# A change to a kernel

A Trainium2 kernel in Tile. Each change is traced through the code before it is run; then its result is given, and at the end why.

## The inputs

From the reference program:

~~~python
D_MODEL = 1024
BATCH = 1
SEQ = 256
DEPTH = 2
PLE_DIM = 256
ROPE_THETA = 500000.0
NORM_EPS = 1e-6
Q_BLOCK = 128
DA_HEADS = 4
DA_DQK = 64
DA_DV = 2 * DA_DQK
DA_ROT = DA_DQK // 4
SSD_HEADS = 8
SSD_HEADDIM = 64
SSD_DINNER = SSD_HEADS * SSD_HEADDIM
SSD_GROUPS = 2
SSD_DSTATE = 128
SSD_CONV = 4
SSD_CHUNK = 128
SSD_CONV_DIM = SSD_DINNER + 2 * SSD_GROUPS * SSD_DSTATE
GLA_HEADS = 4
GLA_DK = 64
GLA_DV = 128
GLA_GATE_RANK = 16
GLA_GATE_NORMALIZER = 16.0
GLA_CHUNK = 64
DA_WIDTH = DA_HEADS * DA_DV
GLA_WIDTH = GLA_HEADS * GLA_DV
MIX_WIDTH = DA_WIDTH + SSD_DINNER + GLA_WIDTH
D_FF = -(-8 * D_MODEL // (3 * 256)) * 256
IN_SIZES = (
    DA_HEADS * 2 * DA_DQK,
    DA_HEADS * 2 * DA_DQK,
    DA_WIDTH,
    SSD_DINNER,
    SSD_CONV_DIM,
    SSD_HEADS,
    GLA_HEADS * GLA_DK,
    GLA_HEADS * GLA_DK,
    GLA_WIDTH,
    GLA_WIDTH,
    GLA_GATE_RANK,
)
IN_COLS = sum(IN_SIZES)
IN_SPLITS = tuple(int(v) for v in np.cumsum(IN_SIZES)[:-1])
DEPTH_2 = 4
def setup_inputs(seed=0):
    out = dict(first_inputs(seed))
    for name, value in second_inputs(seed + 1).items():
        if name != "x":
            out[name + "_2"] = value
    return out
def setup_inputs(seed=0):
    import zlib
    import numpy as np
    out = dict(_drawn_inputs(seed))
    spreads = {}
    factors = {'da_q_norm': 5.793,
     'da_k_norm': 5.641,
     'da_lambda_q1': 4.074,
     'da_lambda_k2': 3.647,
     'da_sub_norm': 5.756,
     'ssd_conv_b': 2.928,
     'ssd_norm': 4.26,
     'gla_b_gate': 8.0,
     'gla_norm': 7.303,
     'ffn_norm': 3.312,
     'norm_gain_2': 7.431,
     'moba_qk_gain_2': 8.0,
     'swa_qk_gain_2': 8.0,
     'swa_sinks_2': 200.0}
    for name, (base, spread) in spreads.items():
        noise = np.random.default_rng([zlib.crc32(name.encode()), seed]).standard_normal(out[name].shape)
        drawn = base * np.exp(spread * noise) if base else spread * noise
        out[name] = __import__('jax').numpy.asarray(drawn.astype(out[name].dtype))
    for name, factor in factors.items():
        out[name] = (out[name] * factor).astype(out[name].dtype)
    return out
~~~

## The kernel

This version passes the check below. Parts that the changes do not touch are left out, as marked.

~~~python
# ... lines 1 to 5 stand in the diff
from concourse import mybir
from concourse._compat import with_exitstack
F32 = mybir.dt.float32
F32R = mybir.dt.float32r
BF16 = mybir.dt.bfloat16
I32 = mybir.dt.int32
AF = mybir.ActivationFunctionType
OP = mybir.AluOpType
AX = mybir.AxisListType
PSUM = bass.MemoryType.PSUM
S = 256
D = 1024
FF = 2816
TW = 2048
# ... lines 20 to 23 left out
KINDS = ("sb", "moba", "swa", "sb")
KIND_J = (0, 0, 0, 1)
# ... lines 26 to 32 left out
    for mp in range(FF // 256):
# ... lines 34 to 43 left out
def out_tiles(key, src, i, nk, rows=None):
    out = []
    for half in range(2):
# ... lines 47 to 53 left out
def tile_specs():
    sp = []
    for i in range(2):
        key = f"a{i}"
# ... lines 58 to 70 left out
    for i in range(4):
        key, kind, j = f"b{i}", KINDS[i], KIND_J[i]
# ... lines 73 to 139 left out
def pack(inp):
    inp = {k: np.asarray(v) for k, v in inp.items()}
    specs = tile_specs()
    ws = np.empty((len(specs), 128, TW), np.float32)
    for n, (_, src, i, blocks) in enumerate(specs):
# ... lines 145 to 150 left out
    ada = np.ascontiguousarray(
# ... lines 152 to 155 left out
    def col(key, v):
        o, n = COLS[key]
        cols[:, o:o + n] = np.asarray(v).reshape(n, 128).T
# ... lines 159 to 192 left out
class Net:
    def __init__(self, ctx, tc, A):
        self.tc, self.nc, self.A = tc, tc.nc, A
        nc = self.nc
        self.const = ctx.enter_context(tc.tile_pool(name="const", bufs=1))
        self.raw = ctx.enter_context(tc.tile_pool(name="raw", bufs=3))
        self.spl = ctx.enter_context(tc.tile_pool(name="spl", bufs=4))
        self.araw = ctx.enter_context(tc.tile_pool(name="araw", bufs=2))
        self.act = ctx.enter_context(tc.tile_pool(name="act", bufs=1))
        self.wk = ctx.enter_context(tc.tile_pool(name="wk", bufs=2))
        self.ps = {k: ctx.enter_context(tc.tile_pool(name=k, bufs=n, space=PSUM))
                   for k, n in (("st", 1), ("mm", 3), ("sp", 3), ("pt", 1))}
        self.tid = {k: n for n, (k, _, _, _) in enumerate(tile_specs())}
# ... lines 206 to 211 left out
            nc.sync.dma_start(self.x[m], A["xt"][:, 2 * m:2 * m + 2, :])
        nc.sync.dma_start(self.cols, A["cols"])
        nc.sync.dma_start(self.cf, A["cf"])
# ... lines 215 to 220 stand in the diff
        self.load_rows(self.r2, 2 * NROW1)
    def col(self, key, j=0, n=1):
        o, w = COLS[key]
        return self.cols[:, o + j:o + j + n]
# ... lines 225 to 227 left out
    def row(self, key, j=0, n=None):
        o, w = ROWS[key]
        t, o = (self.r2, o - 2 * NROW1) if o >= 2 * NROW1 else (self.r1, o % NROW1)
        return t[:, o + j:o + j + (w if n is None else n)]
    def slot(self, shape, name, tags, dtype=F32):
        n = self.turn.get(name, 0)
        self.turn[name] = n + 1
        return self.act.tile(shape, dtype, tag=tags[n % len(tags)], name=name)
    def c(self, key):
        o, w = CF[key]
        return self.cf[:, o:o + w]
    def b(self, key):
        o, w = CB[key]
        return self.cb[:, o:o + w]
    def t(self, shape, name, dtype=F32, bufs=None, pool=None):
        kw = {} if bufs is None else {"bufs": bufs}
# ... lines 244 to 250 stand in the diff
        parts = []
        for h in range(2):
            wh = self.spl.tile([128, TW // 2], F32R, tag="wh", name="wh")
            wl = self.spl.tile([128, TW // 2], F32R, tag="wl", name="wl")
            src = raw[:, h * (TW // 2):(h + 1) * (TW // 2)]
            if dve:
                nc.vector.tensor_copy(wh, src)
            else:
# ... lines 259 to 264 stand in the diff
        return get
    def mm3(self, out, a, b, start, stop, **kw):
# ... lines 267 to 273 stand in the diff
    def rsqrt(self, ss, n, mean, name):
        v = self.nc.vector
        w = self.t([128, 4, n], name, bufs=2)
        m, h, y, q = w[:, 0], w[:, 1], w[:, 2], w[:, 3]
        v.tensor_scalar(m, ss, mean, EPS, op0=OP.mult, op1=OP.add)
        v.tensor_scalar(y.bitcast(I32), m.bitcast(I32), -0.5, 1597463007.0, op0=OP.mult, op1=OP.add)
        v.tensor_scalar(h, m, -0.5, None, op0=OP.mult)
        for _ in range(3):
            if n <= 2:
# ... lines 283 to 285 left out
                for c in cs:
                    v.scalar_tensor_tensor(y[:, c], q[:, c], 1.5, y[:, c], op0=OP.add, op1=OP.mult)
            else:
                v.tensor_tensor(q, y, y, op=OP.mult)
                v.tensor_tensor(q, q, h, op=OP.mult)
                v.scalar_tensor_tensor(y, q, 1.5, y, op0=OP.add, op1=OP.mult)
        return y
    def stat(self, m, c):
        nc = self.nc
        if m == 0 and c == 0:
            self.ss = self.bank("st")
        sq = self.t([128, S], "sqc", bufs=2)
        nc.scalar.activation(sq, self.x[m][:, c], AF.Square)
        for t in range(2):
# ... lines 300 to 312 stand in the diff
            lo = self.t([128, 2, S], f"al{m}", F32R, pool=self.act)
            out += [(hi[:, c], lo[:, c]) for c in range(2)]
        later = []
        for k, (hi, lo) in enumerate(out):
            if k % 2 == 0:
                pair = self.slot([128, 2, S], "ntmp", ("hh10", "hl10", "hh9", "hl9"))
            tmp = pair[:, k % 2]
            nc.vector.scalar_tensor_tensor(tmp, self.x[k // 2][:, k % 2], gain[:, k:k + 1], rb, op0=OP.mult, op1=OP.mult)
            if shift is None:
                nc.scalar.activation(hi, tmp, AF.Copy)
            else:
                nc.scalar.activation(hi, tmp, AF.Identity, bias=shift[:, k:k + 1])
            later.append((hi, lo, tmp, k))
        for hi, lo, tmp, k in later:
            if shift is None:
                nc.vector.tensor_sub(lo, tmp, hi.bitcast(F32))
# ... lines 329 to 337 stand in the diff
            hi = self.t([128, 2, S], f"ah{m}", F32R, pool=self.act)
            lo = self.t([128, 2, S], f"al{m}", F32R, pool=self.act)
# ... lines 340 to 346 stand in the diff
            k = 2 * m + c
            if gate is None:
                nc.vector.tensor_add(x[:, c], x[:, c], ps[:, c])
# ... lines 350 to 395 stand in the diff
            hs += [(hi[:, c], lo[:, c]) for c in range(2)]
# ... lines 397 to 413 stand in the diff
        c = self.A["c"]
        nc.gpsimd.dma_start(self.ca, bass.AP(tensor=c.tensor, offset=c.offset, ap=[[0, 128], [1, D]]))
        nc.scalar.activation(self.ca, self.ca, AF.Silu)
        self.mods = [self.const.tile([128, 48], F32, name=f"mod{i}") for i in range(4)]
        self.ada_n = 0
    def ada_step(self, n=1):
        nc = self.nc
        for _ in range(n):
            i, j = divmod(self.ada_n, 48)
            if i == 4:
                return
            self.ada_n += 1
            raw = self.araw.tile([128, D], F32, tag="araw", name="araw")
            nc.sync.dma_start(raw, self.A["ada"][48 * i + j])
            with self.tc.issue_after(self.last):
                nc.vector.scalar_tensor_tensor(raw, raw, 1.0, self.ca, op0=OP.mult, op1=OP.mult,
                                               accum_out=self.mods[i][:, j:j + 1])
    def ada(self, i):
        nc = self.nc
        self.ada_step(max(0, 48 * (i + 1) - self.ada_n))
        mod = self.mods[i]
        nc.vector.tensor_add(mod, mod, self.col(("ada_b", i), 0, 48))
        res = {}
        for n, nm in enumerate(("sh1", "sc1", "g1", "sh2", "sc2", "g2")):
            res[nm] = mod[:, 8 * n:8 * n + 8]
        for h, nm in enumerate(("sc1", "sc2")):
            g = self.t([128, 8], f"gain{i}{h}", pool=self.const)
            nc.vector.scalar_tensor_tensor(g, res[nm], 1.0, self.col(("norm_gain", i, h), 0, 8),
                                           op0=OP.add, op1=OP.mult)
            res[nm] = g
        return res
    def qzero(self):
        self.qz = []
        for j in range(2):
            q = self.const.tile([128, 2, 2, S], F32, name=f"qz{j}")
# ... lines 449 to 457 stand in the diff
    def av(self, yp, c, s, v, j, a):
        mm = self.nc.tensor.matmul
        o = yp[64 * s:64 * s + 64, c]
        mm(o, v[:, 0, j * 64:j * 64 + 64], a[:, 0:256], start=True, stop=False, skip_group_check=True)
        mm(o[:, 128:256], v[:, 1, j * 64:j * 64 + 64], a[:, 256:384], start=False, stop=True, skip_group_check=True)
    def put_y(self, g, ps):
        hi = self.t([128, 2, S], f"hh{g}", F32R, pool=self.act)
# ... lines 465 to 506 stand in the diff
        ident, mask = self.b("ident"), self.b("mlt")
        yp = self.c2(self.bank("st"))
        for c in range(2):
            for s in range(2):
                zp = self.bank("sp")
                z0, z1, z = zp[:, 0:256], zp[:, 256:384], zp[:, 0:384]
                kw = dict(skip_group_check=True)
                mm(z0, kt[:, c, 0:128], q[:, c, s], start=True, stop=False, **kw)
                mm(z1, kt[:, c, 128:256], q[:, c, s, 128:256], start=False, stop=False, **kw)
                mm(z0[:, 0:128], ident, mask, start=False, stop=False, **kw)
                mm(z1, ident, mask, start=False, stop=True, **kw)
                e = self.t([128, 384], "sbe", bufs=4)
                nc.scalar.activation(e, z, AF.Abs)
                nc.scalar.activation(e, e, AF.Exp, scale=-1.0)
                nc.scalar.activation(e, e, AF.Ln, bias=1.0)
                sp = e
                nc.vector.scalar_tensor_tensor(sp, z, 0.0, e, op0=OP.max, op1=OP.add)
# ... lines 524 to 530 left out
    def rot_tables(self, key, name):
# ... lines 532 to 536 left out
        for n in range(2):
            g1 = self.row((name,), 64 * n, 32)[:, None, :].to_broadcast([128, 2, 32])
            g2 = self.row((name,), 64 * n + 32, 32)[:, None, :].to_broadcast([128, 2, 32])
            nc.vector.tensor_mul(ta[:, n, :, 0:32], cos, g1)
            nc.vector.tensor_mul(ta[:, n, :, 32:64], cos, g2)
            nc.vector.scalar_tensor_tensor(tb[:, n, :, 0:32], sin, -1.0, g2, op0=OP.mult, op1=OP.mult)
            nc.vector.tensor_mul(tb[:, n, :, 32:64], sin, g1)
        return ta, tb
    def head_stats(self, ps, ss, n):
# ... lines 546 to 565 stand in the diff
            tmp = self.slot(shape, "rx", ("hh6", "hl6"))
            rr = r[:, n * w:(n + 1) * w][:, :, None].to_broadcast([128, w, 64])
            nf = nt.rearrange("p t h d -> p (t h) d")
            v.tensor_mul(nf, nf, rr)
            ta, tb = (x[:, which][:, :, None, :] for x in tabs)
            half = [128, 2, nh, 32]
            v.tensor_mul(o, nt, ta.to_broadcast(shape))
            v.tensor_mul(tmp[:, :, :, 0:32], nt[:, :, :, 32:64], tb[:, :, :, 0:32].to_broadcast(half))
            v.tensor_mul(tmp[:, :, :, 32:64], nt[:, :, :, 0:32], tb[:, :, :, 32:64].to_broadcast(half))
            v.tensor_add(o, o, tmp)
            out.append(o)
        return out
    def flip(self, o, npair):
        ps = self.bank("pt")
        pv = ps[:, 0:npair * 256].rearrange("p (c s) -> p c s", s=S)
        for t in range(2):
            for c in range(npair):
                self.nc.tensor.transpose(pv[:, c, t * 128:(t + 1) * 128],
                                         o[:, t, 2 * c:2 * c + 2].rearrange("p h d -> p (h d)"), self.c("ident"))
        return pv
    def soft_heads(self, g, q, kt, v, own_kv, sinks=None):
        nc, mm = self.nc, self.nc.tensor.matmul
        ident, mask = self.b("ident"), self.b("mqk")
        kw = dict(skip_group_check=True)
        yp = self.c2(self.bank("st"))
        for c in range(2):
            for s in range(2):
# ... lines 593 to 607 left out
                else:
                    sink, nsink = sinks
                    nc.vector.scalar_tensor_tensor(nm, mx, -0.125, nsink[:, hd:hd + 1].to_broadcast([128, 2]),
                                                   op0=OP.mult, op1=OP.min)
                e = self.t([128, 384], "sbe", bufs=4)
                nc.scalar.activation(e[:, 0:128], sp[:, 0:128], AF.Exp, scale=0.125, bias=nm[:, 0:1],
                                     accum_out=sm[:, 0:1])
                nc.scalar.activation(e[:, 128:384], sp[:, 128:384], AF.Exp, scale=0.125, bias=nm[:, 1:2],
                                     accum_out=sm[:, 1:2])
                if sinks is not None:
                    es = self.t([128, 2], "ses", bufs=4)
                    nc.scalar.activation(es, nm, AF.Exp, bias=sink[:, hd:hd + 1])
# ... lines 620 to 624 left out
                pt = self.bank("pt")
                for n in range(3):
                    nc.tensor.transpose(pt[:, 128 * n:128 * n + 128], p[:, 128 * n:128 * n + 128], self.c("ident"))
                a = self.t([128, 384], "att", bufs=3)
# ... lines 629 to 643 stand in the diff
        def flip(x):
            o, v = x
            q = self.put_q(self.flip(o[0], 2), 2)
            kt = self.slot([128, 2, S], "kt", ("hh7", "hl7"))
# ... lines 648 to 682 stand in the diff
        nc.gpsimd.dma_start(w, self.A["pos"])
        pf = self.const.tile([128, 2], F32, name="posf")
# ... lines 685 to 690 left out
        c2 = float(np.float32(round((2 * math.pi - c1) * 2 ** 19) / 2 ** 19))
        c3 = 2 * math.pi - c1 - c2
        big = 12582912.0
        for s in (16384.0, 1.0):
            v.tensor_scalar(k, ang, 1.0 / (2 * math.pi * s), big, op0=OP.mult, op1=OP.add)
            v.tensor_scalar(k, k, big, None, op0=OP.subtract)
            for cc in (c1, c2, c3):
                v.scalar_tensor_tensor(ang, k, -cc * s, ang, op0=OP.mult, op1=OP.add)
        v.tensor_scalar(ang, ang, -3.1415925, 3.1415925, op0=OP.max, op1=OP.min)
        nc.scalar.activation(k, ang, AF.Abs)
        v.tensor_scalar(k, k, -1.0, math.pi / 2, op0=OP.mult, op1=OP.add)
        nc.scalar.activation(self.sinp, ang, AF.Sin)
        nc.scalar.activation(self.cosp, k, AF.Sin)
    def tm512(self, key, a):
        ps = [self.bank() for _ in range(2)]
        for h in range(2):
            wt = self.w(*key, h)
# ... lines 708 to 717 left out
    def put_chunks(self, m, cs, ts, ps, gain=None):
        nc = self.nc
        hi, lo = (x[:, cs, ts] for x in self.y_pair(m))
# ... lines 721 to 742 left out
        nc.scalar.activation(e, e, AF.Exp, scale=-1.0)
        nc.scalar.activation(e, e, AF.Ln, bias=1.0)
        return e
    def ssd(self, i, xc, zs, sm):
        nc, v, mm = self.nc, self.nc.vector, self.nc.tensor.matmul
        ident = self.c("ident")
        kw = dict(skip_group_check=True)
# ... lines 750 to 779 left out
        pb = self.bank("sp")
# ... lines 781 to 792 left out
        for t in range(2):
            ts = slice(t * 128, (t + 1) * 128)
            py = self.bank("st")
            for g in range(2):
# ... lines 797 to 799 left out
                md = self.t([128, 4, 128], "sg", bufs=3)
# ... lines 801 to 829 left out
            gain = self.row(("ssd_norm", i))
# ... lines 831 to 833 left out
            pt = self.bank("pt")
# ... lines 835 to 882 left out
    def da_flip(self, o, hp):
        pv = self.bank("sp").rearrange("p (c s) -> p c s", c=2)
# ... lines 885 to 890 left out
    def da_heads(self, hp, q, kt, vv, nlam, gsub):
        nc, v, mm = self.nc, self.nc.vector, self.nc.tensor.matmul
        ident, mask = self.b("ident"), self.b("mqk")
        kw = dict(skip_group_check=True)
        yp = self.bank("st").rearrange("p (t h d) -> p t h d", t=2, h=2)
        for c in range(2):
# ... lines 897 to 899 left out
            for s in range(2):
# ... lines 901 to 905 left out
                two = slice(2 * s, 2 * s + 2)
# ... lines 907 to 920 left out
            pt = self.bank("pt")
            for n in range(3):
                nc.tensor.transpose(pt[:, 128 * n:128 * n + 128], d[:, 128 * n:128 * n + 128], self.c("ident"))
# ... lines 924 to 937 left out
        pt = self.c2(self.bank("pt"))
        for t in range(2):
            for c in range(2):
                nc.tensor.transpose(pt[:, c, t * 128:(t + 1) * 128], y[:, 2 * t + c], self.c("ident"))
        self.put_chunks(hp, slice(0, 2), slice(0, S), pt, gsub)
    def gla_gates(self, i, sm):
        nc, v, mm = self.nc, self.nc.vector, self.nc.tensor.matmul
# ... lines 945 to 947 left out
        for t in range(2):
            mm(pl[0:16, 128 * t:128 * t + 128], sm[:, t, 8:24], self.c("ident"), start=True, stop=True,
               skip_group_check=True)
        lr = self.t([16, S], "lrt", bufs=1)
        nc.scalar.activation(lr, pl[0:16, 0:256], AF.Copy)
        pg = self.c2(self.bank("sp"))
# ... lines 954 to 961 left out
        nc.scalar.activation(l, l, AF.Exp, scale=-1.0)
        nc.scalar.activation(l, l, AF.Ln, bias=1.0)
# ... lines 964 to 968 left out
    def gla(self, i, pq, pk, cum, vv, gs):
        nc, v, mm = self.nc, self.nc.vector, self.nc.tensor.matmul
        kw = dict(skip_group_check=True)
        ident = self.c("ident")
# ... lines 973 to 977 left out
        nc.scalar.activation(e, cum, AF.Exp, scale=1.0 / 16)
        v.scalar_tensor_tensor(qd, pq, 0.125, e, op0=OP.mult, op1=OP.mult)
# ... lines 980 to 983 left out
        nc.scalar.activation(ki, cum, AF.Exp, scale=-1.0 / 16)
        v.tensor_mul(ki, pk, ki)
        last = c4(cum)[:, :, 63:64]
        dec = self.t([128, 8, 1], "gdec", bufs=1)
        nc.scalar.activation(dec, last, AF.Exp, scale=1.0 / 16)
        v.tensor_sub(c4(ke), last.to_broadcast([128, 8, 64]), c4(cum))
        nc.scalar.activation(ke, ke, AF.Exp, scale=1.0 / 16)
# ... lines 991 to 995 left out
        kt = self.slot([128, 2, S], "gkt", ("hl10",))
# ... lines 997 to 1015 left out
        for t in range(2):
# ... lines 1017 to 1033 left out
            v.tensor_reduce(ss, sq, axis=AX.X, op=OP.add)
            r = self.rsqrt(ss, 4, 1.0 / 128, "nr4")
            y = self.t([128, 4, 128], "sg", bufs=3)
# ... lines 1037 to 1039 left out
            pt = self.bank("pt").rearrange("p (c s) -> p c s", c=4)
            for h in range(4):
                nc.tensor.transpose(pt[:, h], y[:, h], ident)
            for m in range(2):
                self.put_chunks(4 + m, slice(0, 2), ts, pt[:, 2 * m:2 * m + 2], self.col(("gla_norm", i)))
    def first_setup(self):
        nc = self.nc
        self.angles()
        self.gst = []
        for j in range(6):
# ... lines 1050 to 1072 stand in the diff
        sw = self.t([128, 192], "smw", bufs=1)
        nc.gpsimd.dma_start(sw, self.A["wsm"][i].rearrange("p k c -> p (k c)"))
        sh, sl = (self.t([128, 192], n, F32R, bufs=1) for n in ("smh", "sml"))
# ... lines 1076 to 1081 left out
        self.tm(psm, lambda o, n: (sh[:, o:o + n], sl[:, o:o + n]), a, 24)
# ... lines 1083 to 1085 left out
        for nm in ("z", "gg"):
            ps = self.tm512((key, nm), a)
            for t in range(2):
                o = self.t([128, 512], f"fb{nm}{t}", bufs=1)
                nc.scalar.activation(o, ps[t], AF.Silu)
                gates.append(o)
        pk = self.pin_exp()
# ... lines 1093 to 1101 left out
        pq, pkk = self.c2(self.bank()), self.c2(self.bank())
# ... lines 1103 to 1111 left out
        ok = self.da_rotate(self.tm512((key, "k"), a), 1, (ta, tb))
        kts = []
        for hp in range(2):
            kt = self.slot([128, 2, S], "dkt", ("hl6", "hl7"))
            v.tensor_copy(kt, self.da_flip(ok, hp))
            kts.append(kt)
        pv = self.tm512((key, "v"), a)
# ... lines 1119 to 1125 left out
    def ple_p(self, i, key):
        nc = self.nc
        p = self.t([128, 2, S], "sq", bufs=1)
        nc.gpsimd.dma_start(p, self.A["pt"][i])
        ph, pl = (self.t([128, 2, S], n, F32R, bufs=1) for n in ("gv0", "gv1"))
        self.split(ph, pl, p)
        wt = self.w(key, "pp")
        self.pps = []
        for m in range(4):
            ps = self.c2(self.bank("mm" if m % 2 else "sp"))
            for kk in range(2):
                for c in range(2):
                    self.mm3(ps[:, c], wt(kk * 1024 + 256 * m + 128 * c, 128), (ph[:, kk], pl[:, kk]),
                             start=(kk == 0 and c == 0), stop=(kk == 1), skip_group_check=True)
            o = self.t([128, 2, S], ("fbz0", "fbz1", "fbgg0", "fbgg1")[m], bufs=1)
            nc.scalar.activation(o, ps, AF.Copy)
            self.pps.append(o)
# ... lines 1143 to 1165 stand in the diff
        n.block2(i)
    for m in range(4):
        tc.nc.sync.dma_start(out[:, 2 * m:2 * m + 2], n.x[m])
def kernel(**inputs):
    import concourse.bacc as bacc
    from concourse.bass_utils import run_bass_kernel_spmd
# ... lines 1172 to 1174 left out
    for name in _ARGS:
        a = np.ascontiguousarray(packed[name])
        arrays[f"in_{name}_dram"] = a
        A[name] = nc.dram_tensor(f"in_{name}_dram", a.shape, mybir.dt.from_np(a.dtype), kind="ExternalInput").ap()
    out = nc.dram_tensor("out_0_dram", (128, 8, S), F32, kind="ExternalOutput").ap()
# ... lines 1180 to 1184 left out
~~~

## The check

Each version is built for the chip and then run in the instruction-level simulator with its race detector on. The run must end, and the outputs must be finite and agree with the reference within bounds. A version can fail by a data race, a semaphore race, a deadlock, NaN or inf, wrong values, a read of memory that it has not written, or a refusal by the build. The simulator fills memory that was never written with NaN and refuses most reads of bytes that still belong to an earlier tile. Tile gives a tile its slot at its first write; tiles of one tag take their slots in the order in which the code first writes them, while other ready work may be reordered; a deadlock over slots is found when the kernel is built.

## Change 1, to the kernel above

~~~diff
--- before.py
+++ after.py
@@ -1,5 +1,5 @@
 import math
-from contextlib import ExitStack, contextmanager
+from contextlib import ExitStack, nullcontext
 import numpy as np
 import concourse.bass as bass
 import concourse.tile as tile
@@ -215,6 +215,7 @@
         self.ones = self.const.tile([128, 128], F32, name="ones")
         nc.vector.memset(self.ones, 1.0)
         self.turn = {}
+        self.todo, self.nxt = [], None
     def rest(self):
         nc, A = self.nc, self.A
         nc.scalar.dma_start(self.cb, A["cb"])
@@ -244,7 +245,7 @@
         return (pool or self.wk).tile(shape, dtype, tag=name, name=name, **kw)
     def bank(self, tag="mm"):
         return self.ps[tag].tile([128, 512], F32, tag=tag, name=tag)
-    def w(self, *key, dve=False):
+    def w(self, *key, dve=False, shift=None):
         nc = self.nc
         raw = self.raw.tile([128, TW], F32, tag="raw", name="raw")
         nc.sync.dma_start(raw, self.A["ws"][self.tid[key]])
@@ -259,6 +260,11 @@
                 nc.scalar.activation(wh, src, AF.Copy)
             self.last = nc.vector.tensor_sub(wl, src, wh.bitcast(F32)).ins
             parts.append((wh, wl))
+        if shift is not None:
+            s, acc = shift
+            nc.vector.tensor_scalar(acc, raw[:, 0:S], s[:, 0:1], None, op0=OP.mult)
+            for k in range(1, 8):
+                nc.vector.scalar_tensor_tensor(acc, raw[:, S * k:S * k + S], s[:, k:k + 1], acc, op0=OP.mult, op1=OP.add)
         def get(o, n):
             h, o = divmod(o, TW // 2)
             return parts[h][0][:, o:o + n], parts[h][1][:, o:o + n]
@@ -267,7 +273,7 @@
         mm = self.nc.tensor.matmul
         mm(out, a[0], b[0], start=start, stop=False, **kw)
         mm(out, a[0], b[1], start=False, stop=False, **kw)
-        mm(out, a[1], b[0], start=False, stop=stop, **kw)
+        return mm(out, a[1], b[0], start=False, stop=stop, **kw).ins
     def split(self, hi, lo, src):
         self.nc.scalar.activation(hi, src, AF.Copy)
         self.last = self.nc.vector.tensor_sub(lo, src, hi.bitcast(F32)).ins
@@ -300,13 +306,21 @@
             nc.tensor.matmul(self.ss[:, t:t + 1], sq[:, t * 128:(t + 1) * 128], self.ones[:, 0:1],
                              start=(m == 0 and c == 0 and t == 0), stop=(m == 3 and c == 1),
                              skip_group_check=True)
-    def normed(self, gain, shift=None, fill=None):
-        nc = self.nc
+    def stats(self, behind=None):
+        with self.tc.issue_after(behind) if behind is not None else nullcontext():
+            for m in self.todo:
+                for c in range(2):
+                    self.stat(m, c)
+        self.todo = []
+    def spread(self):
         y = self.rsqrt(self.ss[:, 0:2], 2, 1.0 / D, "nrm")
         rb = self.ss[:, 256:512]
         for t in range(2):
-            nc.tensor.matmul(rb[:, t * 128:(t + 1) * 128], y[:, t:t + 1].to_broadcast([128, 128]), self.c("ident"),
-                             start=True, stop=True)
+            self.nc.tensor.matmul(rb[:, t * 128:(t + 1) * 128], y[:, t:t + 1].to_broadcast([128, 128]),
+                                  self.c("ident"), start=True, stop=True)
+        return y, rb
+    def normed(self, rb, gain, shift=None):
+        nc = self.nc
         out = []
         for m in range(4):
             hi = self.t([128, 2, S], f"ah{m}", F32R, pool=self.act)
@@ -329,9 +343,57 @@
             else:
                 nc.vector.scalar_tensor_tensor(lo, tmp, shift[:, k:k + 1], hi.bitcast(F32),
                                                op0=OP.add, op1=OP.subtract)
-        if fill is not None:
-            fill()
         return out
+    def scale(self, m):
+        nc = self.nc
+        gain, first = self.nxt
+        if m == 0:
+            self.pre = []
+        hi, lo = (self.act.tile([128, 2, S], F32R, tag=f"{n}{first + m}", name=f"u{n}") for n in ("hh", "hl"))
+        for c in range(2):
+            g = gain[:, 2 * m + c:2 * m + c + 1]
+            nc.scalar.activation(hi[:, c], self.x[m][:, c], AF.Copy, scale=g)
+            nc.vector.scalar_tensor_tensor(lo[:, c], self.x[m][:, c], g, hi[:, c].bitcast(F32),
+                                           op0=OP.mult, op1=OP.subtract)
+            self.pre.append((hi[:, c], lo[:, c]))
+    def ahead(self, keys, gain, shift=None, tokens=False, banks=("mm", "mm"), dve=False):
+        nc, mm = self.nc, self.nc.tensor.matmul
+        u = self.pre
+        acc = None if shift is None else self.t([128, 2, S], "sg", bufs=3)
+        ws = [self.w(*k, dve=dve, shift=None if shift is None else (shift, acc[:, n])) for n, k in enumerate(keys)]
+        ps = [self.c2(self.bank(b)) for b in banks]
+        make = self.tm_jobs if tokens else self.fm_jobs
+        def part(n, ks):
+            jobs = make(ps[n], ws[n], u, S) if tokens else make(ps[n], ws[n], u)
+            return self.mm3s([j for j in jobs if j[0] in ks], True, 7 in ks)
+        last = part(0, range(4))
+        self.stats(last)
+        last = part(1, range(4))
+        with self.tc.issue_after(last):
+            y, rb = self.spread()
+        part(0, range(4, 8))
+        part(1, range(4, 8))
+        h = self.normed(rb, gain, shift)
+        rbs = self.t([128, S], "sqc", bufs=2)
+        nc.scalar.activation(rbs, rb, AF.Copy)
+        bias = None
+        if shift is not None:
+            pb = self.bank("pt")
+            if tokens:
+                for n in range(2):
+                    mm(pb[:, S * n:S * n + S], self.ones, acc[:, n], start=True, stop=True, skip_group_check=True)
+                bias = self.slot([128, 2, S], "brow", ("hh8",))
+                nc.scalar.activation(bias, self.c2(pb), AF.Copy)
+            else:
+                for n in range(2):
+                    for c in range(2):
+                        mm(pb[:, 2 * n + c:2 * n + c + 1], acc[:, n, 128 * c:128 * c + 128], self.ones[:, 0:1],
+                           start=True, stop=True, skip_group_check=True)
+                bias = self.t([128, 4], "bcol")
+                nc.vector.tensor_copy(bias, pb[:, 0:4])
+        return h, ps, y, rbs, bias
+    def times(self, out, ps, rb):
+        self.nc.vector.tensor_mul(out, ps, rb[:, None, :].to_broadcast([128, 2, S]))
     def plain(self):
         out = []
         for m in range(4):
@@ -340,7 +402,7 @@
             self.split(hi, lo, self.x[m])
             out += [(hi[:, c], lo[:, c]) for c in range(2)]
         return out
-    def add_x(self, m, ps, gate, stat=True):
+    def add_x(self, m, ps, gate):
         nc = self.nc
         x = self.x[m]
         for c in range(2):
@@ -350,46 +412,54 @@
             else:
                 nc.vector.scalar_tensor_tensor(x[:, c], ps[:, c], gate[:, k:k + 1], x[:, c],
                                                op0=OP.mult, op1=OP.add)
-            if stat:
-                self.stat(m, c)
-    def mm3s(self, jobs, late, **kw):
+        self.todo.append(m)
+    def mm3s(self, jobs, late, final=True):
         mm = self.nc.tensor.matmul
-        n = len(jobs)
-        seq = []
-        for out, a, b, s, lo_b in jobs:
-            seq.append((out, a[0], b[0], s))
-            late_one = (out, a[0], b[1], False) if lo_b else (out, a[1], b[0], False)
-            other = (out, a[1], b[0], False) if lo_b else (out, a[0], b[1], False)
-            if late:
-                seq.append(other)
-            else:
-                seq += [late_one, other]
-        if late:
-            for out, a, b, s, lo_b in jobs:
-                seq.append((out, a[0], b[1], False) if lo_b else (out, a[1], b[0], False))
+        seq, end = [], []
+        for k, out, a, b, s, lo_b in jobs:
+            one, two = (out, a[0], b[1], False), (out, a[1], b[0], False)
+            if not lo_b:
+                one, two = two, one
+            seq += [(out, a[0], b[0], s), two]
+            (end if late else seq).append(one)
+        seq += end
         for q, (out, x, y, s) in enumerate(seq):
-            mm(out, x, y, start=s, stop=(q == len(seq) - 1), skip_group_check=True)
-    def fm(self, ps, wt, a, base=0, nk=8, late=False):
-        self.mm3s([(ps[:, c], wt(base + 256 * k + 128 * c, 128), a[k], k == 0 and c == 0, True)
-                   for k in range(nk) for c in range(2)], late)
+            r = mm(out, x, y, start=s, stop=(final and q == len(seq) - 1), skip_group_check=True)
+        return r.ins
+    def fm_jobs(self, ps, wt, a, base=0):
+        return [(k, ps[:, c], wt(base + 256 * k + 128 * c, 128), a[k], k == 0 and c == 0, True)
+                for k in range(8) for c in range(2)]
+    def tm_jobs(self, ps, wt, a, n):
+        return [(k, ps[:, t], tuple(x[:, t * 128:(t + 1) * 128] for x in a[k]), wt(n * k, n), k == 0 and t == 0, False)
+                for k in range(8) for t in range(2)]
+    def fm(self, ps, wt, a, base=0, late=False):
+        return self.mm3s(self.fm_jobs(ps, wt, a, base), late)
     def tm(self, ps, wt, a, n, late=False):
-        self.mm3s([(ps[:, t], tuple(x[:, t * 128:(t + 1) * 128] for x in a[k]), wt(n * k, n), k == 0 and t == 0, False)
-                   for k in range(8) for t in range(2)], late)
+        return self.mm3s(self.tm_jobs(ps, wt, a, n), late)
     def pin_exp(self):
         return self.tc.keep_in_program_order(
             self.nc.scalar.preload_act_table_set("natural_log_exp_and_others"))
-    def ffn(self, key, f, gate, stat):
-        nc = self.nc
+    def ffn(self, key, gate, gain, shift=None, f=None, nxt=None):
+        nc, v = self.nc, self.nc.vector
         hs = []
         for mp in range(11):
-            wg, wu = self.w(key, "g", mp), self.w(key, "u", mp)
-            pg = self.bank("sp").rearrange("p (c s) -> p c s", c=2)
-            pu = self.bank().rearrange("p (c s) -> p c s", c=2)
-            self.fm(pg, wg, f, late=(mp == 0))
-            self.fm(pu, wu, f, late=(mp == 0))
-            sg = self.t([128, 2, S], "sg", bufs=3)
-            nc.scalar.activation(sg, pg, AF.Silu)
-            nc.vector.tensor_mul(sg, pu, sg)
+            if mp == 0 and f is None:
+                f, (pg, pu), _, rb, bias = self.ahead([(key, "g", 0), (key, "u", 0)], gain, shift, banks=("sp", "mm"))
+                sg, tu = (self.t([128, 2, S], "sg", bufs=3) for _ in range(2))
+                self.times(sg, pg, rb)
+                self.times(tu, pu, rb)
+                for c in range(2):
+                    nc.scalar.activation(sg[:, c], sg[:, c], AF.Silu, bias=bias[:, c:c + 1])
+                for c in range(2):
+                    v.scalar_tensor_tensor(sg[:, c], tu[:, c], bias[:, 2 + c:3 + c], sg[:, c], op0=OP.add, op1=OP.mult)
+            else:
+                wg, wu = self.w(key, "g", mp), self.w(key, "u", mp)
+                pg, pu = self.c2(self.bank("sp")), self.c2(self.bank())
+                self.fm(pg, wg, f, late=(mp < 2))
+                self.fm(pu, wu, f, late=(mp < 2))
+                sg = self.t([128, 2, S], "sg", bufs=3)
+                nc.scalar.activation(sg, pg, AF.Silu)
+                v.tensor_mul(sg, pu, sg)
             hi = self.t([128, 2, S], f"hh{mp}", F32R, pool=self.act)
             lo = self.t([128, 2, S], f"hl{mp}", F32R, pool=self.act)
             self.split(hi, lo, sg)
@@ -397,17 +467,25 @@
             self.ada_step(2)
         wt = None
         for mp in range(4):
-            ps = self.bank("mm" if mp == 1 else "sp").rearrange("p (c s) -> p c s", c=2)
+            ps = self.c2(self.bank("mm" if mp == 1 else "sp"))
             for k in range(22):
                 b = mp * 22 + k
                 if b % 8 == 0:
                     wt = self.w(key, "d", b // 8)
-                if b % 11 == 5:
-                    self.ada_step(2)
+                if b % 11 == 5 and mp < 3:
+                    self.ada_step(3)
                 for c in range(2):
-                    self.mm3(ps[:, c], wt(256 * (b % 8) + 128 * c, 128), hs[k], start=(k == 0 and c == 0),
-                             stop=(k == 21), skip_group_check=True)
-            self.add_x(mp, ps, gate, stat)
+                    last = self.mm3(ps[:, c], wt(256 * (b % 8) + 128 * c, 128), hs[k], start=(k == 0 and c == 0),
+                                    stop=(k == 21), skip_group_check=True)
+                if k == 11 and nxt is not None:
+                    self.stats(last)
+                    if mp == 3:
+                        nxt()
+                        for m in range(3):
+                            self.scale(m)
+            self.add_x(mp, ps, gate)
+        if nxt is not None:
+            self.scale(3)
     def ada_start(self):
         nc = self.nc
         self.ca = self.const.tile([128, D], F32, name="ca")
@@ -449,9 +527,17 @@
             self.nc.gpsimd.memset(q, 0.0)
             self.qz.append(q)
         self.qn = 0
-    def put_q(self, ps, n, scale=1.0):
+    def put_q(self, ps, n, scale=1.0, bias=None):
         q = self.qz[self.qn % 2]
         self.qn += 1
+        if bias is not None:
+            b8 = self.t([128, 2], "b8")
+            self.nc.vector.tensor_scalar(b8, bias, scale, None, op0=OP.mult)
+            for c in range(n):
+                self.nc.scalar.activation(q[0:64, c, 0], ps[0:64, c], AF.Identity, scale=scale, bias=b8[0:64, c:c + 1])
+                self.nc.vector.tensor_scalar(q[64:128, c, 1], ps[64:128, c], bias[64:128, c:c + 1], scale,
+                                             op0=OP.add, op1=OP.mult)
+            return q
         self.nc.scalar.activation(q[0:64, 0:n, 0], ps[0:64], AF.Copy, scale=scale)
         self.nc.vector.tensor_scalar(q[64:128, 0:n, 1], ps[64:128], scale, None, op0=OP.mult)
         return q
@@ -465,42 +551,62 @@
         lo = self.t([128, 2, S], f"hl{g}", F32R, pool=self.act)
         self.split(hi, lo, ps)
         return [(hi[:, c], lo[:, c]) for c in range(2)]
-    def out_proj(self, key, ys, gate, order):
+    def out_proj(self, key, ys, gate, order, ahead=True):
         for half in range(2):
             acc = [self.c2(self.bank()) for _ in range(2)]
             for n, t in enumerate(order):
                 wt = self.w(key, "o", half, t)
-                for kk in range(4):
-                    for m in range(4):
-                        self.mm3(acc[m // 2][:, m % 2], wt(kk * 512 + 128 * m, 128), ys(4 * t + kk),
-                                 start=(n == 0 and kk == 0 and m % 2 == 0), stop=(n == len(order) - 1 and kk == 3),
-                                 skip_group_check=True)
+                end = n == len(order) - 1
+                at = [(kk, m) for kk in range(4) for m in range(4)]
+                if half and end:
+                    at.sort(key=lambda x: (x[1] // 2, x[0]))
+                for kk, m in at:
+                    last = self.mm3(acc[m // 2][:, m % 2], wt(kk * 512 + 128 * m, 128), ys(4 * t + kk),
+                                    start=(n == 0 and kk == 0 and m % 2 == 0), stop=(end and kk == 3),
+                                    skip_group_check=True)
+                if half and n == 0:
+                    self.stats(last)
+                    if ahead:
+                        self.scale(0)
+                        self.scale(1)
             for m in range(2):
                 self.add_x(2 * half + m, acc[m], gate)
+                if half and ahead:
+                    self.scale(2 + m)
     def c2(self, ps):
         return ps.rearrange("p (c s) -> p c s", c=2)
     def groups(self, key, proj, flip, heads, gate):
         ys = []
-        with ExitStack() as ctx:
-            cur = flip(proj(0))
-            for g in range(4):
-                ys += heads(g, *cur)
-                if g < 3:
-                    cur = flip(proj(g + 1))
-            self.out_proj(key, lambda k: ys[k], gate, (0, 1))
-    def sb(self, key, h, gate):
-        nc = self.nc
+        cur = flip(proj(0))
+        for g in range(4):
+            ys += heads(g, *cur)
+            if g < 3:
+                cur = flip(proj(g + 1))
+        self.out_proj(key, lambda k: ys[k], gate, (0, 1))
+    def sb(self, key, gain, shift, gate):
+        nc, v = self.nc, self.nc.vector
+        h, (pq0, pk0), _, rb, bias = self.ahead([(key, "q", 0), (key, "k", 0)], gain, shift, dve=True)
+        self.pin_exp()
         def proj(g):
-            pq, pk, pv = (self.c2(self.bank()) for _ in range(3))
-            self.fm(pq, self.w(key, "q", g, dve=True), h, late=(g == 0))
-            q = self.put_q(pq, 2, 0.125)
-            self.fm(pk, self.w(key, "k", g, dve=True), h, late=(g == 0))
             kt = self.slot([128, 2, S], "kt", ("hh7", "hl7"))
-            nc.vector.tensor_copy(kt, pk)
-            self.tm(pv, self.w(key, "v", g, dve=True), h, 256)
-            v = self.slot([128, 2, S], "vt", ("hh8", "hl8"))
-            nc.vector.tensor_copy(v, pv)
-            return q, kt, v
+            if g == 0:
+                tq = self.t([128, 2, S], "sg", bufs=3)
+                self.times(tq, pq0, rb)
+                q = self.put_q(tq, 2, 0.125, bias[:, 0:2])
+                self.times(kt, pk0, rb)
+                for c in range(2):
+                    v.tensor_scalar(kt[:, c], kt[:, c], bias[:, 2 + c:3 + c], None, op0=OP.add)
+            else:
+                pq, pk = (self.c2(self.bank()) for _ in range(2))
+                self.fm(pq, self.w(key, "q", g, dve=True), h)
+                q = self.put_q(pq, 2, 0.125)
+                self.fm(pk, self.w(key, "k", g, dve=True), h)
+                v.tensor_copy(kt, pk)
+            pv = self.c2(self.bank())
+            self.tm(pv, self.w(key, "v", g, dve=True), h, 256, late=(g == 0))
+            vt = self.slot([128, 2, S], "vt", ("hh8", "hl8"))
+            v.tensor_copy(vt, pv)
+            return q, kt, vt
         self.groups(key, proj, lambda x: x, self.sb_heads, gate)
     def sb_heads(self, g, q, kt, v):
         nc, mm = self.nc, self.nc.tensor.matmul
@@ -546,20 +652,25 @@
         sq = self.slot([128, n * 64], "hsq", ("hh9", "hl9"))
         self.nc.scalar.activation(sq, ps, AF.Square)
         self.nc.vector.tensor_reduce(ss, sq.rearrange("p (h d) -> p h d", d=64), axis=AX.X, op=OP.add)
-    def rotate(self, parts, tabs, nh):
+    def rotate(self, parts, tabs, nh, y=None):
         v = self.nc.vector
         w = 2 * nh
         nw = len(parts) * w
         ss = self.t([128, nw], f"hss{nw}")
         nts = []
-        for n, (ps, _) in enumerate(parts):
+        for n, (ps, _, bias) in enumerate(parts):
             nt = self.slot([128, 2, nh, 64], "rn", ("hh4", "hl4"))
-            self.nc.scalar.activation(nt.rearrange("p t h d -> p t (h d)"), ps, AF.Copy)
+            nf = nt.rearrange("p t h d -> p t (h d)")
+            if y is None:
+                self.nc.scalar.activation(nf, ps, AF.Copy)
+            else:
+                for t in range(2):
+                    v.scalar_tensor_tensor(nf[:, t], ps[:, t], y[:, t:t + 1], bias, op0=OP.mult, op1=OP.add)
             self.head_stats(nt.rearrange("p t h d -> p (t h d)"), ss[:, n * w:(n + 1) * w], w)
             nts.append(nt)
         r = self.rsqrt(ss, nw, 1.0 / 64, f"hr{nw}")
         out = []
-        for n, (ps, which) in enumerate(parts):
+        for n, (ps, which, _) in enumerate(parts):
             shape = [128, 2, nh, 64]
             nt = nts[n]
             o = self.slot(shape, "ro", ("hh5", "hl5"))
@@ -629,15 +740,21 @@
                 nc.scalar.activation(a, pt[:, 0:384], AF.Copy)
                 self.av(yp, c, s, v, 2 * c + s if own_kv else s, a)
         return self.put_y(g, yp)
-    def moba(self, key, h, gate):
-        nc = self.nc
+    def moba(self, key, gain, shift, gate):
+        nc = self.nc
+        h, first, y0, _, bias = self.ahead([(key, "q", 0), (key, "k", 0)], gain, shift, tokens=True)
+        self.pin_exp()
         tabs = self.rot_tables(key, "moba")
         def proj(g):
-            pq, pk, pv = (self.c2(self.bank()) for _ in range(3))
-            self.tm(pq, self.w(key, "q", g), h, 256, late=(g == 0))
-            self.tm(pk, self.w(key, "k", g), h, 256, late=(g == 0))
-            o = self.rotate([(pq, 0), (pk, 1)], tabs, 4)
-            self.tm(pv, self.w(key, "v", g), h, 256)
+            if g == 0:
+                o = self.rotate([(first[n], n, bias[:, n]) for n in range(2)], tabs, 4, y0)
+            else:
+                pq, pk = (self.c2(self.bank()) for _ in range(2))
+                self.tm(pq, self.w(key, "q", g), h, 256)
+                self.tm(pk, self.w(key, "k", g), h, 256)
+                o = self.rotate([(pq, 0, None), (pk, 1, None)], tabs, 4)
+            pv = self.c2(self.bank())
+            self.tm(pv, self.w(key, "v", g), h, 256, late=(g == 0))
             v = self.slot([128, 2, S], "vt", ("hh8", "hl8"))
             nc.scalar.activation(v, pv, AF.Copy)
             return o, v
@@ -648,35 +765,38 @@
             nc.vector.tensor_copy(kt, self.flip(o[1], 2))
             return q, kt, v, True
         self.groups(key, proj, flip, self.soft_heads, gate)
-    def swa(self, key, h, gate):
-        nc = self.nc
+    def swa(self, key, gain, shift, gate):
+        nc, v = self.nc, self.nc.vector
+        h, (pkv, pq0), y0, _, bias = self.ahead([(key, "kv"), (key, "q", 0)], gain, shift, tokens=True)
+        self.pin_exp()
         tabs = self.rot_tables(key, "swa")
         sink = self.row(("sinks",))
         nsink = self.t([128, 16], "nsink", bufs=1, pool=self.const)
-        nc.vector.tensor_scalar(nsink, sink, -1.0, None, op0=OP.mult)
-        pkv = self.c2(self.bank())
-        self.tm(pkv, self.w(key, "kv"), h, 256, late=True)
-        v = self.slot([128, 2, 128], "swv", ("hh8",))
-        nc.scalar.activation(v, pkv[:, :, 128:256], AF.Copy)
-        ok = self.rotate([(pkv[:, :, 0:128], 1)], tabs, 2)
+        v.tensor_scalar(nsink, sink, -1.0, None, op0=OP.mult)
+        vt = self.slot([128, 2, 128], "swv", ("hh9",))
+        for t in range(2):
+            v.scalar_tensor_tensor(vt[:, t], pkv[:, t, 128:256], y0[:, t:t + 1], bias[:, 0, 128:256],
+                                   op0=OP.mult, op1=OP.add)
+        ok = self.rotate([(pkv[:, :, 0:128], 1, bias[:, 0, 0:128])], tabs, 2, y0)
         kt = self.slot([128, S], "swk", ("hh7",))
-        nc.vector.tensor_copy(kt, self.flip(ok[0], 1)[:, 0])
+        v.tensor_copy(kt, self.flip(ok[0], 1)[:, 0])
         def proj(g):
+            if g == 0:
+                return self.rotate([(pq0, 0, bias[:, 1])], tabs, 4, y0)
             pq = self.c2(self.bank())
-            self.tm(pq, self.w(key, "q", g), h, 256, late=(g == 0))
-            return self.rotate([(pq, 0)], tabs, 4)
+            self.tm(pq, self.w(key, "q", g), h, 256, late=(g == 1))
+            return self.rotate([(pq, 0, None)], tabs, 4)
         def flip(o):
-            return self.put_q(self.flip(o[0], 2), 2), kt, v, False, (sink, nsink)
+            return self.put_q(self.flip(o[0], 2), 2), kt, vt, False, (sink, nsink)
         self.groups(key, proj, flip, self.soft_heads, gate)
+    def set2(self, i):
+        self.md = self.ada(i)
+        self.nxt = self.md["sc1"], 0
     def block2(self, i):
-        nc = self.nc
-        key, kind = f"b{i}", KINDS[i]
-        md = self.ada(i)
-        h = self.normed(md["sc1"], md["sh1"])
-        self.pin_exp()
-        getattr(self, kind)(key, h, md["g1"])
-        f = self.normed(md["sc2"], md["sh2"])
-        self.ffn(key, f, md["g2"], i < 3)
+        key, md = f"b{i}", self.md
+        self.nxt = md["sc2"], 4
+        getattr(self, KINDS[i])(key, md["sc1"], md["sh1"], md["g1"])
+        self.ffn(key, md["g2"], md["sc2"], md["sh2"], nxt=(lambda: self.set2(i + 1)) if i < 3 else None)
     def angles(self):
         nc, v = self.nc, self.nc.vector
         w = self.const.tile([128, 2], I32, name="pos")
@@ -1050,23 +1170,31 @@
             g = self.const.tile([128, 256], F32, name=f"gst{j}")
             nc.gpsimd.memset(g, 0.0)
             self.gst.append(g)
+    def set1(self, i):
+        self.nxt = self.col(("attn_norm", i), 0, 8), 0
     def block1(self, i):
-        nc, v = self.nc, self.nc.vector
         key = f"a{i}"
         self.yt = {}
-        a = self.normed(self.col(("attn_norm", i), 0, 8))
-        self.mix(i, key, a)
+        self.mix(i, key)
         ys = [(hi[:, c], lo[:, c]) for hi, lo in (self.yt[m] for m in range(6)) for c in range(2)]
-        self.out_proj(key, lambda k: ys[k], None, (1, 2, 0))
-        f = self.normed(self.col(("ffn_norm", i), 0, 8), None, lambda: self.ple_p(i, key))
-        self.ffn(key, f, None, False)
+        self.out_proj(key, lambda k: ys[k], None, (1, 2, 0), False)
+        self.stats()
+        gain = self.col(("ffn_norm", i), 0, 8)
+        f = self.normed(self.spread()[1], gain)
+        self.ple_p(i, key)
+        self.ffn(key, None, gain, f=f)
         self.ple(i, key)
-    def mix(self, i, key, a):
+    def mix(self, i, key):
         nc, v = self.nc, self.nc.vector
+        a, first, _, rb, _ = self.ahead([(key, "x", m) for m in range(2)], self.col(("attn_norm", i), 0, 8))
         xc = []
         for m in range(4):
-            ps = self.c2(self.bank())
-            self.fm(ps, self.w(key, "x", m), a, late=(m == 0))
+            if m < 2:
+                ps = self.t([128, 2, S], "sg", bufs=3)
+                self.times(ps, first[m], rb)
+            else:
+                ps = self.c2(self.bank())
+                self.fm(ps, self.w(key, "x", m), a, late=(m == 2))
             xc.append(self.conv(i, m, ps))
         self.r1 = self.t([128, NROW1], "r1", pool=self.const)
         self.load_rows(self.r1, i * NROW1)
@@ -1143,23 +1271,31 @@
     def ple(self, i, key):
         nc, v = self.nc, self.nc.vector
         a = self.plain()
+        self.todo = []
+        if i == 0:
+            self.set1(1)
+        else:
+            self.set2(0)
         for m in range(4):
-            ps = self.c2(self.bank())
-            self.fm(ps, self.w(key, "pg", m), a, late=(m == 0))
+            ps = self.c2(self.bank("sp" if m % 2 else "mm"))
+            last = self.fm(ps, self.w(key, "pg", m), a, late=(m == 0))
+            self.stats(last)
             g = self.t([128, 2, S], "sg", bufs=3)
             nc.scalar.activation(g, ps, AF.Tanh, scale=0.5)
             v.scalar_tensor_tensor(g, g, 1.0, self.pps[m], op0=OP.add, op1=OP.mult)
             for c in range(2):
                 v.scalar_tensor_tensor(self.x[m][:, c], g[:, c], 0.5, self.x[m][:, c], op0=OP.mult, op1=OP.add)
-                self.stat(m, c)
+            self.todo.append(m)
+            self.scale(m)
 _ARGS = ("ws", "ada", "wsm", "wg2", "cols", "rows", "cf", "cb", "xt", "pt", "pos", "c")
 @with_exitstack
 def kernel_body(ctx: ExitStack, tc: tile.TileContext, A, out):
     n = Net(ctx, tc, A)
     tc.nc.scalar.preload_act_table_set("silu_and_others")
+    n.set1(0)
     for m in range(4):
-        for c in range(2):
-            n.stat(m, c)
+        n.scale(m)
+        n.todo.append(m)
     for i in range(2):
         n.block1(i)
     for i in range(4):
~~~

### Trace

1. Hunks, in the diff's order.
 - Imports: `nullcontext` replaces `contextmanager`.
 - `__init__`: `todo` and `nxt` are added.
 - `w`: takes `shift` and fills `acc` from `raw` on VectorE.
 - `mm3`: returns an instruction.
 - `stats`, `spread`, `normed`: the old norm split up, in the `st` bank.
 - `scale`: writes tags `hh/hl{first+m}`.
 - `ahead`: banks `mm`/`sp`, `st`, `pt`; tags `sg`, `sqc`, `bcol`, `brow` on `hh8`.
 - `add_x`, `mm3s`, `fm_jobs`, `tm_jobs`: deferred statistics, split jobs.
 - `ffn`: first pair through `ahead`, `nxt` in the down projection.
 - `put_q`: bias branch, tag `b8`.
 - `out_proj`: new order in the last half, `scale` calls.
 - `groups`, `sb`, `rotate`, `moba`: g = 0 uses products already taken.
 - `swa`: the same, and `swv` moves from `hh8` to `hh9`.
 - `block1`, `block2`, `mix`, `ple`, `kernel_body`: callers.

2. `w` with shift. `acc` sums `raw[:, S*k:S*k+S] * s[:, k:k+1]` for k = 0..7, which covers 8·256 = 2048 = `TW`. `tm_jobs` with n = 256 reads `wt(256*k, 256)` and `fm_jobs` reads `256*k+128*c`, so both agree with that blocking. The operands are SBUF fp32 with an SBUF pointer scalar, which is legal on VectorE. `raw` has 3 slots and two calls use two; `wh` has 4 slots and two calls use exactly four. No third weight is taken before `part(1, range(4, 8))`, so slots suffice.

3. Does the split accumulation lose partial sums? `part(0, range(4))` sets start only at k = 0, c = 0. The second part has no start, and each `ps[n]` has its own bank. Between the two parts only the `st` bank receives a matmul with start. The Trainium skill's PSUM page says such a start clears bits in its own bank only, so the later matmuls add. Stop appears only when 7 is in `ks`, and the skill says it has no effect on hardware anyway.

4. Statistics. `add_x` appends m. In `out_proj`, half 1 and n = 0 runs `stats` for m = 0 and 1, which opens `ss`. `ahead` runs m = 2 and 3. In `ffn`, mp = 1, 2, 3 at k == 11 run m = 0, 1, 2, and the next `ahead` runs 3. No other `st` tile is taken between these. In `ple`, `self.todo = []` drops the entries left by a `ffn` without `nxt`, then appends 0..3. Each m is counted once. The row broadcast at columns 256:512 starts only after `rsqrt` has read columns 0:2, through `y`.

5. Does `issue_after` make a cycle? Its edges go to instructions on the engine of `last`, which is TensorE. The stat matmuls follow `part(0, range(4))`, and that part reads `u` for m = 0 and 1 only. It does not depend on those stats. No cycle.

6. Does `scale(0..2)` at mp == 3, k == 11 overwrite live `hs`? `hs[k]` belongs to `hh{k//2}`, so k = 0..11 covers `hh0` to `hh5`, all already read; k = 12..21 uses `hh6` to `hh10`. The writes go to `hh0`, `hh1`, `hh2`, and `scale(3)` to `hh3` comes after the loop. In `out_proj`, `first` is 4, so `hh4` to `hh7` are written while `ys` are on `hh0` to `hh3`. Closed by `self.nxt = md["sc2"], 4`.

7. ada counts. Each `ffn` now gives 22 + 6·3 = 40 steps. After two block-1 calls 80 are done, against 48 needed by `set2(0)`; then 120 against 96, 160 against 144, and 192 against 192. Enough, and `ada` also fills a shortfall itself.

8. `ahead` bias. With `tokens`, `mm(pb[:, S*n:S*n+S], self.ones, acc[:, n])` gives the column sum on all 128 partitions, and the two halves fill 512 columns of one bank. Without tokens, columns 2n+c hold the bias of channel block c. `sg` holds `acc`, then `sg` and `tu` in `ffn`, three tiles in three slots. `acc` has been read by the `pb` matmuls before the slot is wanted for mp = 1. These close.

9. `moba`: `bias` sits on `hh8`. It is read in `rotate` for g = 0, before `vt` is first written on `hh8` or `hl8`. No later reader exists, so the `vt` slot is freed in order.

10. `swa`: `bias` sits on `hh8` until `proj(0)`, and `swv` now sits elsewhere: `vt = self.slot([128, 2, 128], "swv", ("hh9",))`. Who else takes `hh9` while `vt` lives? `vt` is returned by `flip` for every group: `return self.put_q(self.flip(o[0], 2), 2), kt, vt, False, (sink, nsink)`, and `soft_heads` reads it in `self.av(yp, c, s, v, ...)` for g = 0..3. Its life therefore runs from before the kv rotate to the last head of group 3.

11. `rotate` calls `self.head_stats(...)` once per part, and that does `sq = self.slot([128, n * 64], "hsq", ("hh9", "hl9"))`. `slot` picks `tags[n % len(tags)]` with the counter kept under the name `hsq`, so successive calls alternate between `hh9` and `hl9`. The pool `act` has `bufs=1`, so each tag has one slot.

12. Run `swa`. The two `scalar_tensor_tensor` writes give `vt` the slot `hh9`. The kv rotate then makes one `hsq` tile, and `proj(0)` makes the next through `self.rotate([(pq0, 0, bias[:, 1])], tabs, 4, y0)`. Whatever the counter was on entry, one of these two asks for `hh9`. With two calls in each of four `moba` groups the parity does not matter for this.

13. Can that tile get its slot? It needs `vt` released, and release comes after all of its accessors, including the `av` matmuls of groups 0 to 3. Those need `q` for group 0, or `kt`, both of which come from `rotate`: `r` is computed by `rsqrt(ss, ...)`, and `ss` comes from reducing the very `sq` tile that is waiting. If the kv call is the one on `hh9`, `kt` never appears; if it is the q call, `q` never appears. Either way the group-0 heads, and so the release of `vt`, wait on `sq`, which waits on that release. The cycle is closed.

14. Could the order of first writes avoid it? `vt` is written before the rotate in code, and its tag's tiles are first written in code order, so `sq` cannot take `hh9` earlier. In the old code `swv` was on `hh8`, a tag that the printed `swa` lines use for nothing else, so no such cycle existed there.

15. Remaining places. `put_q` with bias gives (x + b)·0.125 on the lower half and 0.125·x + `b8` on the upper call, the same value in both. `times` broadcasts `rbs` from SBUF beside one PSUM input, which is legal. The conv scratch tags are left out, so nothing rests on them.

16. Weighing. The slot cycle on `hh9` in `swa` is independent of scheduling and is found at build, before any value is computed. No other fault was found. The forecast is a deadlock over slots, met while building the `swa` block.

Verdict before the run: it deadlocks (chance of passing: 4 in 100).

### Result

The version deadlocked.

~~~text
DeadlockException: Deadlock detected!
Tile araw_18863 (needed by I-18864, InstDMACopy from kernel.py::505) is waiting for a slot of tag 'araw' (without tag= or offset=, a tile's tag is its name) of pool 'araw' (bufs=2); all of that tag's slots are held by araw_18732, araw_18735.
Tile rn_17666 (needed by I-17667, InstActivation from kernel.py::665) is waiting for a slot of tag 'hh4' of pool 'act' (bufs=1); all of that tag's slots are held by rn_17428.
Tile hsq_17431 (needed by I-17432, InstActivation from kernel.py::653) is waiting for a slot of tag 'hh9' of pool 'act' (bufs=1); all of that tag's slots are held by swv_17424.
Tile wh_18347 (needed by I-18349, InstActivation from kernel.py::260) is waiting for a slot of tag 'wh' (without tag= or offset=, a tile's tag is its name) of pool 'spl' (bufs=4); all of that tag's slots are held by wh_18225, wh_18229, wh_18283, wh_18287.
Tile raw_18525 (needed by I-18526, InstDMACopy from kernel.py::251) is waiting for a slot of tag 'raw' (without tag= or offset=, a tile's tag is its name) of pool 'raw' (bufs=3); all of that tag's slots are held by raw_18345, raw_18432, raw_18507.
If the tiles on a line above must be live at the same time, raise bufs= for their tag or give some of them another tag.
  line 1316, in kernel: with tile.TileContext(nc) as tc:
~~~

## Trying a fix

Steps 10 to 14 found this: `hsq_17431`, the kv call's square tile, wants `hh9`, held by `swv_17424`. The other lines queue behind it. `swv` needs a tag that neither `hsq` nor the `brow` bias on `hh8` takes; `hl8` already carries `vt` through the same `soft_heads` in `moba`.

~~~diff
--- before.py
+++ after.py
@@ -774,5 +774,5 @@
         nsink = self.t([128, 16], "nsink", bufs=1, pool=self.const)
         v.tensor_scalar(nsink, sink, -1.0, None, op0=OP.mult)
-        vt = self.slot([128, 2, 128], "swv", ("hh9",))
+        vt = self.slot([128, 2, 128], "swv", ("hl8",))
         for t in range(2):
             v.scalar_tensor_tensor(vt[:, t], pkv[:, t, 128:256], y0[:, t:t + 1], bias[:, 0, 128:256],
~~~

With `swv` on `hl8`, both `hsq` calls find their slots, and the bias keeps `hh8` until group 0 is rotated. `moba` keeps `vt` on `hl8` beside its own rotary tables, so left-out lines of the shared helpers likely claim nothing there. Space does not grow, since the `ffn` tile of that tag is larger. The remaining risk is values or a race in the reordered code, which no run has reached yet. Chance of passing: 80 in 100.

The patched version passed the check.

The run confirms that `swv` on `hl8` ends the deadlock and that the build, the race detector and the values pass; the patched version was not run on a chip. The patch cures the fault for the check, adds no order that the printed lines show and gives up nothing of the change. That the left-out helper lines leave `hl8` alone was a guess, which the pass supports. The printed code shows no other place to mend.

## Why change 1 failed

The deciding rule is a slot's life: where a tag has one slot, as in this kernel's pool `act` with `bufs=1`, a tile keeps that slot from its first write to its last accessor, so a tile that is first written after it, and on which one of its accessors depends, cannot share the tag. The check's rule on first writes and the code's tags give it. Before the change `swv` sat on `hh8`, which neither tag of `hsq` touches, and no `brow` tile existed.

On a chip. The build stops while the instructions are being ordered, so no program exists and nothing reaches a chip.

The trace in hindsight. The forecast was right. Steps 10 to 13 decided it: they set the long life of `vt` against the alternating `hsq` tags. The message settles step 13's open branch: the kv call is the one on `hh9`, so `kt` never appears.

Step 15 is false in "(x + b)·0.125 on the lower half and 0.125·x + `b8` on the upper call". The code gives `q[0:64, c, 0]` the Identity activation with `bias=b8[0:64, c:c + 1]`, so 0.125·x + `b8`; `q[64:128, c, 1]` gets (x + bias)·0.125. The two are the same value up to rounding, so nothing follows from the swap.

Step 3 is false in "only the `st` bank receives a matmul with start". Between the two halves of `ps[0]`, `part(1, range(4))` also starts, in the bank of `ps[1]`. That is another bank, so the bits of `ps[0]` stay set and the step's conclusion stands.

Recounted and holding: 22 + 18 = 40 ada steps, `wh` 4 slots, `hs` on `hh0` to `hh10`. The patched version passed with one tag changed, which bears out step 16's finding of no other fault, as far as the check sees.

To carry over. When a long-lived tile is moved to another tag of a `bufs=1` pool, list every other tile that takes that tag, alternating `slot` tags included, between its first write and last read. Then check whether any of its accessors depends on any of them.
